# A change to a kernel

A Trainium2 kernel in Tile for eight cores. Each change is traced through the code before it is run; then its result is given, and at the end why.

## The inputs

From the reference program:

~~~python
D_MODEL = 2048
BATCH = 1
SEQ = 256
DEPTH = 2
N_EVEN = (DEPTH + 1) // 2
N_ODD = DEPTH // 2
A_KEY = 128
A_VAL = 128
A_HEADS = D_MODEL // A_VAL
A_KDIM = A_HEADS * A_KEY
A_WIDTH = A_HEADS * A_VAL
A_CHUNK = 64
A_F_MIN = 1e-6
B_HEAD_DIM = 64
B_WIDTH = D_MODEL
B_HEADS = B_WIDTH // B_HEAD_DIM
B_GROUPS = 4
B_STATE = 128
B_CONV = 4
B_CHUNK = 128
B_CONV_CH = B_WIDTH + 2 * B_GROUPS * B_STATE
EVEN_IN_SIZES = (A_KDIM, A_KDIM, A_WIDTH, A_WIDTH, B_WIDTH, B_CONV_CH, B_HEADS)
EVEN_IN = sum(EVEN_IN_SIZES)
EVEN_MIX = A_WIDTH + B_WIDTH
C_WIDTH = D_MODEL
C_KERNEL = 31
FFN_HIDDEN = -(-8 * D_MODEL // (3 * 256)) * 256
RMS_EPS = 1e-6
LN_EPS = 1e-5
kernel_name = 'hgrn2_mamba2_conformer_hybrid'
~~~

The reference program's inputs, by name, type and shape, before any split over the cores:

~~~text
x: bfloat16 [1, 256, 2048]
mix_pre_g: bfloat16 [2, 2048]
mix_post_g: bfloat16 [2, 2048]
ffn_pre_g: bfloat16 [2, 2048]
ffn_post_g: bfloat16 [2, 2048]
hgrn_lb_logits: bfloat16 [1, 2048]
even_w_in: bfloat16 [1, 2048, 13344]
hgrn_norm_g: bfloat16 [1, 2048]
ssd_conv_w: bfloat16 [1, 4, 3072]
ssd_conv_b: bfloat16 [1, 3072]
ssd_dt_bias: bfloat16 [1, 32]
ssd_a_log: bfloat16 [1, 32]
ssd_d: bfloat16 [1, 32]
ssd_norm_g: bfloat16 [1, 2048]
even_w_out: bfloat16 [1, 4096, 2048]
conf_w1: bfloat16 [1, 2048, 4096]
conf_b1: bfloat16 [1, 4096]
conf_dw_w: bfloat16 [1, 31, 2048]
conf_dw_b: bfloat16 [1, 2048]
conf_ln_g: bfloat16 [1, 2048]
conf_ln_b: bfloat16 [1, 2048]
conf_w2: bfloat16 [1, 2048, 2048]
conf_b2: bfloat16 [1, 2048]
ffn_w_gate: bfloat16 [2, 2048, 5632]
ffn_w_up: bfloat16 [2, 2048, 5632]
ffn_w_down: bfloat16 [2, 5632, 2048]
~~~

## The kernel

This version passes the check below.

~~~python
import numpy as np
import ml_dtypes
import concourse.bass as bass
from concourse import mybir
BF = mybir.dt.bfloat16
F32 = mybir.dt.float32
I32 = mybir.dt.int32
I16 = mybir.dt.int16
ALU = mybir.AluOpType
ACT = mybir.ActivationFunctionType
GROUPS = [list(range(8))]
ALL8 = ("core_a", "core_b", "hbm")
LEVELS = (4, 8, 16, 32, 64, 128)
def input_shard_spec():
    return {
        "ffn_w_gate": (None, None, ALL8),
        "ffn_w_up": (None, None, ALL8),
        "ffn_w_down": (None, ALL8, None),
        "conf_w2": (None, ALL8, None),
        "conf_dw_w": (None, None, ALL8),
        "conf_dw_b": (None, ALL8),
        "conf_ln_g": (None, ALL8),
        "conf_ln_b": (None, ALL8),
        "hgrn_norm_g": (None, ALL8),
        "ssd_norm_g": (None, ALL8),
        "ssd_dt_bias": (None, ALL8),
        "ssd_a_log": (None, ALL8),
        "ssd_d": (None, ALL8),
    }
def const_table():
    cols = {}
    parts = []
    at = 0
    def put(name, arr):
        nonlocal at
        cols[name] = (at, arr.shape[1])
        parts.append(arr.astype(np.float32).astype(ml_dtypes.bfloat16))
        at += arr.shape[1]
    i = np.arange(128)
    s, t = i[:, None], i[None, :]
    put("ident", (s == t))
    put("tri", (s <= t))
    put("sel", (s % 16 == i[None, :16]))
    put("m4", (s // 4 == t // 4) & (s <= t))
    for b in LEVELS[1:]:
        put("m%d" % b, (s // b == t // b) & (s % b < b // 2) & (t % b >= b // 2))
    return np.ascontiguousarray(np.concatenate(parts, axis=1)), cols
def kernel(tc, ins, outs):
    nc = tc.nc
    out = outs[0]
    ins = {n: v[tuple([slice(None)] * len(v.shape))] for n, v in ins.items()}
    pid = nc.partition_id()
    ctab, ccol = const_table()
    cdram = nc.inline_tensor(ctab, name="ctab")
    pair = np.zeros((8, 8), np.float32)
    for c in range(8):
        pair[c, (c // 2) * 2:(c // 2) * 2 + 2] = 1.0 / 512
    pdram = nc.inline_tensor(pair, name="pairtab")
    from contextlib import ExitStack
    es = ExitStack()
    with es:
        cp = es.enter_context(tc.sbuf_pool(name="const", bufs=1))
        wp = es.enter_context(tc.sbuf_pool(name="weights", bufs=13))
        ap_ = es.enter_context(tc.sbuf_pool(name="acts", bufs=1))
        st = es.enter_context(tc.sbuf_pool(name="small", bufs=2))
        pm = es.enter_context(tc.psum_pool(name="pmm", bufs=5))
        ps = es.enter_context(tc.psum_pool(name="psm", bufs=3))
        V, S, G, T, SY = nc.vector, nc.scalar, nc.gpsimd, nc.tensor, nc.sync
        def mmt(name="mm"):
            return pm.tile([128, 512], F32, name=name, tag="mm")
        def smt(name="sm"):
            return ps.tile([128, 512], F32, name=name, tag="sm")
        def wtile():
            return wp.tile([128, 4096], BF, name="w", tag="w")
        def rsqrt(dst, ms, n, eps, scale=1.0):
            x = st.tile([128, n], F32, name="rx_x", tag="rs_x%d" % n)
            S.activation(x[:], ms, ACT.Ln, bias=eps_ap[eps], scale=scale)
            S.activation(dst, x[:], ACT.Exp, scale=-0.5)
        eps_ap = {}
        for e_ in (1e-6, 1e-5):
            t_ = cp.tile([128, 1], F32, name="eps%d" % len(eps_ap))
            V.memset(t_[:], e_)
            eps_ap[e_] = t_[:]
        S.preload_act_table_set("natural_log_exp_and_others")
        def scratch(dtype, sizes):
            w = wtile()[:]
            if dtype == F32:
                w = w.bitcast(F32)
            o, at = [], 0
            for n in sizes:
                o.append(w[:, at:at + n])
                at += n
            return o
        xt = wtile()[:].rearrange("p (a d) -> p a d", a=2)
        xv = ins["x"][0].rearrange("(a p) d -> p a d", p=128)
        for a in range(2):
            SY.dma_start(out=xt[:, a, :], in_=xv[:, a, :])
        cst = cp.tile([128, ctab.shape[1]], BF, name="cst")
        S.dma_start(out=cst[:], in_=cdram[:, :])
        def C(name):
            a, n = ccol[name]
            return cst[:, a:a + n]
        stA = cp.tile([128, 128], BF, name="stA")
        for i, nm in enumerate(("mix_pre_g", "mix_post_g", "ffn_pre_g", "ffn_post_g")):
            S.dma_start(out=stA[32 * i:32 * i + 32, :], in_=ins[nm].rearrange("l (k p) -> (l k) p", p=128))
        w_in = ins["even_w_in"][0].rearrange("(k p) c -> p k c", p=128)
        def load_in(base, width, step=None):
            w = wtile()
            v = w[:].rearrange("p (k c) -> p k c", k=16)
            for k in range(0, 16, 8):
                SY.dma_start(out=v[:, k:k + 8, :width], in_=w_in[:, k:k + 8, bass.ds(base + pid * (step or width), width)])
            return v
        wf = load_in(2048, 256)
        wdt = cp.tile([128, 16, 4], BF, name="wdt")
        SY.dma_start(out=wdt[:], in_=w_in[:, :, bass.ds(13312 + pid * 4, 4)])
        wq = load_in(0, 256)
        wbc = wtile()[:].rearrange("p (k c) -> p k c", k=16)
        for j in range(2):
            SY.dma_start(out=wbc[:, :, j * 128:(j + 1) * 128], in_=w_in[:, :, bass.ds(12288 + 512 * j + (pid // 2) * 128, 128)])
        wxs = load_in(10240, 256)
        dtb = cp.tile([128, 4], BF, name="dtb")
        G.dma_start(out=dtb[:], in_=ins["ssd_dt_bias"].broadcast_to([128, 4]))
        alog = cp.tile([128, 4], BF, name="alog")
        G.dma_start(out=alog[:], in_=ins["ssd_a_log"].broadcast_to([128, 4]))
        dsk = cp.tile([128, 4], BF, name="dsk")
        G.dma_start(out=dsk[:], in_=ins["ssd_d"].broadcast_to([128, 4]))
        stC = cp.tile([5, 512], BF, name="stC")
        for r_, n_, nm in ((0, 4, "ssd_conv_w"), (4, 1, "ssd_conv_b")):
            src = ins[nm][0] if n_ == 4 else ins[nm]
            G.dma_start(out=stC[r_:r_ + n_, 0:256], in_=src[:, bass.ds(pid * 256, 256)])
            G.dma_start(out=stC[r_:r_ + n_, 256:384], in_=src[:, bass.ds(2048 + (pid // 2) * 128, 128)])
            G.dma_start(out=stC[r_:r_ + n_, 384:512], in_=src[:, bass.ds(2560 + (pid // 2) * 128, 128)])
        stB = cp.tile([128, 128], BF, name="stB")
        V.memset(stB[:], 0.0)
        rows = {}
        r_at = 0
        def prow(name, ap, n):
            nonlocal r_at
            rows[name] = r_at
            G.dma_start(out=stB[r_at:r_at + n, :], in_=ap)
            r_at += n
        prow("ag", ins["hgrn_norm_g"].rearrange("a (c p) -> (a c) p", p=128), 2)
        prow("bg", ins["ssd_norm_g"].rearrange("a (c p) -> (a c) p", p=128), 2)
        prow("b1a", ins["conf_b1"][0:1, bass.ds(pid * 256, 256)].rearrange("a (c p) -> (a c) p", p=128), 2)
        prow("b1g", ins["conf_b1"][0:1, bass.ds(2048 + pid * 256, 256)].rearrange("a (c p) -> (a c) p", p=128), 2)
        prow("lng", ins["conf_ln_g"].rearrange("a (c p) -> (a c) p", p=128), 2)
        prow("lnb", ins["conf_ln_b"].rearrange("a (c p) -> (a c) p", p=128), 2)
        prow("b2", ins["conf_b2"].rearrange("a (c p) -> (a c) p", p=128), 16)
        prow("dw", ins["conf_dw_w"][0].rearrange("k (c p) -> (k c) p", p=128), 62)
        assert r_at <= 128, r_at
        dwb = cp.tile([1, 256], BF, name="dwb")
        G.dma_start(out=dwb[:], in_=ins["conf_dw_b"])
        psel = cp.tile([128, 8], F32, name="psel")
        G.dma_start(out=psel[:], in_=pdram[bass.ds(pid, 1), :].broadcast_to([128, 8]))
        xo = wtile()[0:32, 0:2048]
        for a in range(2):
            G.dma_start(out=xo[16 * a:16 * a + 16, :], in_=ins["x"][0, bass.ds(pid * 16 + 128 * a, 16), :])
        wv = load_in(4096, 256)
        wz = load_in(8192, 256)
        wgt = load_in(6144, 256)
        wo_d = ins["even_w_out"][0]
        wo = []
        for j in range(2):
            w = wtile()[:].rearrange("p (k c) -> p k c", k=2)
            SY.dma_start(out=w, in_=wo_d[bass.ds(2048 * j + pid * 256, 256), :].rearrange("(k p) c -> p k c", p=128))
            wo.append(w)
        def load_ffn(l):
            g = ins["ffn_w_gate"][l].rearrange("(k p) c -> p k c", p=128)
            u = ins["ffn_w_up"][l].rearrange("(k p) c -> p k c", p=128)
            gu = []
            for j in range(2):
                pr = []
                for src in (g, u):
                    w = wtile()[:].rearrange("p (k c) -> p k c", k=16)
                    SY.dma_start(out=w, in_=src[:, :, j * 256:(j + 1) * 256])
                    pr.append(w)
                for c in range(2):
                    gu.append((pr[0][:, :, c * 128:(c + 1) * 128], pr[1][:, :, c * 128:(c + 1) * 128]))
            w = wtile()[:].rearrange("p (k c) -> p k c", k=16)
            SY.dma_start(out=w[:, :, 0:128], in_=g[:, :, 512:640])
            SY.dma_start(out=w[:, :, 128:256], in_=u[:, :, 512:640])
            gu.append((w[:, :, 0:128], w[:, :, 128:256]))
            w = wtile()[:].rearrange("p (k c) -> p k c", k=16)
            SY.dma_start(out=w[:, :, 0:64], in_=g[:, :, 640:704])
            SY.dma_start(out=w[:, :, 64:128], in_=u[:, :, 640:704])
            gu.append((w[:, :, 0:128], None))
            dn = []
            d = ins["ffn_w_down"][l]
            for j in range(2):
                w = wtile()[:].rearrange("p (k c) -> p k c", k=2)
                SY.dma_start(out=w, in_=d[j * 256:(j + 1) * 256, :].rearrange("(k p) c -> p k c", p=128))
                dn += [w[:, 0, :], w[:, 1, :]]
            w = wtile()[:].rearrange("p (k c) -> p k c", k=2)
            SY.dma_start(out=w[:, 0, :], in_=d[512:640, :])
            SY.dma_start(out=w[0:64, 1, :], in_=d[640:704, :])
            dn += [w[:, 0, :], w[0:64, 1, :]]
            return gu, dn
        idb = C("ident")
        selb = C("sel")
        trif = cp.tile([128, 128], F32, name="trif")
        V.tensor_copy(trif[:], C("tri"))
        onesM = cp.tile([128, 128], BF, name="onesM")
        V.memset(onesM[:], 1.0 / 2048)
        ones1 = cp.tile([128, 128], F32, name="ones1")
        V.memset(ones1[:], 1.0)
        onesb = cp.tile([1, 128], BF, name="onesb")
        V.memset(onesb[:], 1.0)
        u0T = wtile()[:].rearrange("p (k t) -> p k t", k=16)
        ss0 = st.tile([128, 2], F32, name="ss0")
        junk = ap_.tile([128, 2048], BF, name="junk", tag="rx", bufs=2)
        S.activation(junk[:], xt[:, 0, :], ACT.Square, accum_out=ss0[:, 0:1])
        junk2 = ap_.tile([128, 2048], BF, name="junk2", tag="rx", bufs=2)
        V.scalar_tensor_tensor(junk2[:], xt[:, 1, :], 1.0, xt[:, 1, :], ALU.mult, ALU.mult, accum_out=ss0[:, 1:2])
        pA = cp.tile([128, 128], F32, name="pA")
        pB = cp.tile([128, 128], F32, name="pB")
        def param_transpose(src, dst):
            tp = ps.tile([128, 128], BF, name="tpp", tag="sm")
            T.transpose(tp[:], src[:], idb[:])
            V.tensor_copy(dst[:], tp[:])
        param_transpose(stA, pA)
        r0 = st.tile([128, 2], F32, name="r0")
        xsc = []
        for a in range(2):
            rsqrt(r0[:, a:a + 1], ss0[:, a:a + 1], 1, 1e-6, scale=1.0 / 2048)
            xs_ = ap_.tile([128, 2048], BF, name="xscaled", tag="ut", bufs=2)
            V.tensor_scalar(xs_[:], xt[:, a, :], r0[:, a:a + 1], None, ALU.mult)
            xsc.append(xs_)
        for q in range(4):
            tp = pm.tile([128, 4, 256], BF, name="tp", tag="mm")
            for a in range(2):
                for k in range(4):
                    T.transpose(tp[:, k, a * 128:(a + 1) * 128], xsc[a][:, (q * 4 + k) * 128:(q * 4 + k + 1) * 128], idb[:])
            for k in range(4):
                kt = q * 4 + k
                if k % 2 == 0:
                    V.tensor_scalar(u0T[:, kt, :], tp[:, k, :], pA[:, kt:kt + 1], None, ALU.mult)
                else:
                    S.activation(u0T[:, kt, :], tp[:, k, :], ACT.Copy, scale=pA[:, kt:kt + 1])
        pC = cp.tile([128, 4, 5], F32, name="pC")
        tp = ps.tile([128, 4, 6], BF, name="tpp", tag="sm")
        for c in range(4):
            T.transpose(tp[:, c, 0:5], stC[:, c * 128:(c + 1) * 128], idb[0:5, 0:5])
        V.tensor_copy(pC[:], tp[:, :, 0:5])
        def gvec(which, l):
            return pA[:, which * 32 + l * 16:which * 32 + l * 16 + 16]
        def pcol(name, c=0):
            return pB[:, rows[name] + c:rows[name] + c + 1]
        cdiag = cp.tile([128, 16, 128], BF, name="cdiag")
        for k in range(4):
            for c in range(4):
                V.tensor_scalar(cdiag[:, c * 4 + k, :], idb[:], pC[:, c, k:k + 1], None, ALU.mult)
        def proj_cm(dst, w, c):
            for k in range(16):
                T.matmul(dst, lhsT=w[:, k, c * 128:(c + 1) * 128], rhs=u0T[:, k, :], start=(k == 0), stop=(k == 15))
        act_order = tc.manual_schedule(engines={mybir.EngineType.Activation})
        act_order.__enter__()
        pf = mmt("pf")
        pf2 = mmt("pf2")
        for k in range(16):
            for c, p_ in ((0, pf), (1, pf2)):
                T.matmul(p_[:, 0:256], lhsT=wf[:, k, c * 128:(c + 1) * 128], rhs=u0T[:, k, :], start=(k == 0), stop=(k == 15))
        pdt = smt("pdt")
        for a in range(2):
            for k in range(16):
                T.matmul(pdt[:, a * 4:a * 4 + 4], lhsT=u0T[:, k, a * 128:(a + 1) * 128], rhs=wdt[:, k, :], start=(k == 0), stop=(k == 15))
        pq = mmt("pq")
        for c in range(2):
            proj_cm(pq[:, c * 256:(c + 1) * 256], wq, c)
        fc, ef, nl, B = scratch(F32, [512] * 4)
        for c, p_ in ((0, pf), (1, pf2)):
            V.tensor_scalar(fc[:, c * 256:(c + 1) * 256], p_[:, 0:256], -30.0, None, ALU.max)
        S.activation(ef, fc, ACT.Exp, scale=-1.0)
        S.activation(nl, ef, ACT.Ln, bias=1.0)
        FLOOR = 13.815510557964274
        kk = ap_.tile([128, 512], BF, name="kk")
        V.tensor_tensor(fc, fc, nl, ALU.add)
        V.tensor_scalar(nl, nl, FLOOR, None, ALU.min)
        V.tensor_tensor_scan(B, ones1[:, 0:1].broadcast_to([128, 512]), nl, 0.0, ALU.mult, ALU.add)
        dx = st.tile([128, 8], F32, name="dx")
        V.tensor_tensor(dx[:].rearrange("p (a h) -> p a h", a=2), pdt[:, 0:8].rearrange("p (a h) -> p a h", a=2),
                        dtb[:].unsqueeze(1).broadcast_to([128, 2, 4]), ALU.add)
        dabs = st.tile([128, 8], F32, name="dabs")
        V.scalar_tensor_tensor(dabs[:], dx[:], -1.0, dx[:], ALU.mult, ALU.min)
        S.activation(dabs[:], dabs[:], ACT.Exp)
        S.activation(dabs[:], dabs[:], ACT.Ln, bias=1.0)
        aexp = st.tile([128, 4], F32, name="aexp")
        S.activation(aexp[:], alog[:], ACT.Exp)
        S.activation(kk[:], fc, ACT.Exp, scale=-1.0)
        dt = cp.tile([128, 2, 4], F32, name="dt")
        V.scalar_tensor_tensor(dt[:].rearrange("p a h -> p (a h)"), dx[:], 0.0, dabs[:], ALU.max, ALU.add)
        da = cp.tile([128, 2, 4], F32, name="da")
        V.tensor_tensor(da[:], dt[:], aexp[:].unsqueeze(1).broadcast_to([128, 2, 4]), ALU.mult)
        E = {}
        Es = scratch(BF, [512] * 8)
        Dl = ap_.tile([128, 512], F32, name="Dl", tag="Dl", bufs=2)
        Bv = B.rearrange("p (b m) -> p b m", m=4)
        V.tensor_tensor(Dl[:].rearrange("p (b m) -> p b m", m=4), Bv, Bv[:, :, 1:2].broadcast_to([128, 128, 4]), ALU.subtract)
        for nm, sc in (("q4", -1.0), ("k4", 1.0)):
            E[nm] = Es.pop()
            S.activation(E[nm], Dl[:], ACT.Exp, scale=sc)
        for n_, b in enumerate(LEVELS[1:] + (256,)):
            m = b // 2
            Dl = ap_.tile([128, 512], F32, name="Dl", tag="Dl", bufs=2)
            Bv = B.rearrange("p (b h m) -> p b h m", h=2, m=m)
            Dv = Dl[:].rearrange("p (b h m) -> p b h m", h=2, m=m)
            ref = Bv[:, :, 0, m - 1:m].broadcast_to([128, 512 // b, m])
            G.tensor_tensor(Dv[:, :, 0, :], Bv[:, :, 0, :], ref, ALU.subtract)
            V.tensor_tensor(Dv[:, :, 1, :], ref, Bv[:, :, 1, :], ALU.subtract)
            E[b] = Es.pop()
            S.activation(E[b], Dl[:], ACT.Exp)
        pcs = smt("pcs")
        T.matmul(pcs[:, 0:4], lhsT=trif[:], rhs=da[:, 0, :], start=True, stop=True)
        T.matmul(pcs[:, 4:8], lhsT=ones1[:, 0:128], rhs=da[:, 0, :], start=True, stop=False)
        T.matmul(pcs[:, 4:8], lhsT=trif[:], rhs=da[:, 1, :], start=False, stop=True)
        csT = cp.tile([128, 2, 4], F32, name="csT")
        V.tensor_copy(csT[:].rearrange("p a h -> p (a h)"), pcs[:, 0:8])
        L, Gm, XQ, XK = scratch(BF, [1536, 1536, 512, 512])
        L = L.rearrange("p (h c) -> p h c", h=4)
        Gm = Gm.rearrange("p (h c) -> p h c", h=4)
        for hd in range(4):
            pd = smt("pd")
            l0 = da[:, 0, hd:hd + 1].broadcast_to([128, 128])
            l1 = da[:, 1, hd:hd + 1].broadcast_to([128, 128])
            T.matmul(pd[:, 0:128], lhsT=l0, rhs=trif[:], start=True, stop=True)
            T.matmul(pd[:, 128:256], lhsT=l0, rhs=ones1[:, 0:128], start=True, stop=False)
            T.matmul(pd[:, 128:256], lhsT=l1, rhs=trif[:], start=False, stop=True)
            Dm = st.tile([128, 512], F32, name="Dm", tag="hb")
            V.tensor_scalar(Dm[:, 0:256], pd[:, 0:256], csT[:, 0, hd:hd + 1], 0.0, ALU.subtract, ALU.max)
            V.tensor_scalar(Dm[:, 256:384], pd[:, 128:256], csT[:, 1, hd:hd + 1], 0.0, ALU.subtract, ALU.max)
            S.activation(L[:, hd, :], Dm[:, 0:384], ACT.Exp, scale=-1.0)
        S.preload_act_table_set("silu_and_others")
        qs = ap_.tile([128, 512], BF, name="qs")
        S.activation(qs[:], pq[:], ACT.Silu)
        Sd = ap_.tile([128, 2, 2, 128], BF, name="Sd")
        S01 = ap_.tile([128, 2, 128], BF, name="S01")
        def score_level(b):
            if b == 4:
                V.tensor_tensor(XQ, qs[:], E["q4"], ALU.mult)
                V.tensor_tensor(XK, kk[:], E["k4"], ALU.mult)
                xk, xq = XK, XQ
            else:
                m = b // 2
                X = ap_.tile([128, 512], BF, name="X", tag="X", bufs=2)
                vw = lambda t_: t_.rearrange("p (b h m) -> p b h m", h=2, m=m)
                V.tensor_tensor(vw(X[:])[:, :, 0, :], vw(kk[:])[:, :, 0, :], vw(E[b])[:, :, 0, :], ALU.mult)
                V.tensor_tensor(vw(X[:])[:, :, 1, :], vw(qs[:])[:, :, 1, :], vw(E[b])[:, :, 1, :], ALU.mult)
                xk = xq = X[:]
            psS = smt("psS")
            if b == 256:
                for hd in range(2):
                    T.matmul(psS[:, hd * 128:(hd + 1) * 128], lhsT=xk[:, hd * 256:hd * 256 + 128], rhs=xq[:, hd * 256 + 128:hd * 256 + 256], start=True, stop=True)
                V.tensor_copy(S01[:].rearrange("p h t -> p (h t)"), psS[:, 0:256])
                return
            for j in range(4):
                T.matmul(psS[:, j * 128:(j + 1) * 128], lhsT=xk[:, j * 128:(j + 1) * 128], rhs=xq[:, j * 128:(j + 1) * 128], start=True, stop=True)
            msk = C("m%d" % b).unsqueeze(1).broadcast_to([128, 4, 128])
            Sdv = Sd[:].rearrange("p h a t -> p (h a) t")
            pv3 = psS[:].rearrange("p (j t) -> p j t", j=4)
            if b == 4:
                V.tensor_tensor(Sdv, pv3, msk, ALU.mult)
            else:
                V.copy_predicated(Sdv, msk.bitcast(I16), pv3)
        xpad = ap_.tile([128, 4, 259], BF, name="xpad")
        V.memset(xpad[:, :, 0:3], 0.0)
        xbc = ap_.tile([128, 4, 256], BF, name="xbc")
        def conv_pair(w, base):
            px = mmt("px")
            for c in range(2):
                proj_cm(px[:, c * 256:(c + 1) * 256], w, c)
            V.tensor_copy(xpad[:, base:base + 2, 3:259], px[:].rearrange("p (c t) -> p c t", c=2))
            for c in range(base, base + 2):
                pc = smt("pc")
                for k in range(4):
                    T.matmul(pc[:, 0:256], lhsT=cdiag[:, c * 4 + k, :], rhs=xpad[:, c, k:k + 256], start=(k == 0), stop=(k == 3))
                S.activation(xbc[:, c, :], pc[:, 0:256], ACT.Silu, bias=pC[:, c, 4:5])
        score_level(4)
        score_level(8)
        conv_pair(wbc, 2)
        for b in LEVELS[2:] + (256,):
            score_level(b)
        conv_pair(wxs, 0)
        vtok = ap_.tile([128, 2, 256], BF, name="vtok")
        zs = ap_.tile([128, 2, 256], BF, name="zs")
        gs = ap_.tile([128, 2, 256], BF, name="gs")
        def proj_tm(w):
            p_ = mmt("ptm")
            for a in range(2):
                for k in range(16):
                    T.matmul(p_[:, a * 256:(a + 1) * 256], lhsT=u0T[:, k, a * 128:(a + 1) * 128], rhs=w[:, k, :], start=(k == 0), stop=(k == 15))
            return p_
        BT, CT = xbc[:, 2, :], xbc[:, 3, :]
        pcb = smt("pcb")
        T.matmul(pcb[:, 0:256], lhsT=BT[:, 0:128], rhs=CT, start=True, stop=True)
        T.matmul(pcb[:, 256:384], lhsT=BT[:, 128:256], rhs=CT[:, 128:256], start=True, stop=True)
        CB = ap_.tile([128, 384], BF, name="CB")
        V.tensor_tensor(CB[:, 0:128], pcb[:, 0:128], C("tri"), ALU.mult)
        V.tensor_copy(CB[:, 128:256], pcb[:, 128:256])
        V.tensor_tensor(CB[:, 256:384], pcb[:, 256:384], C("tri"), ALU.mult)
        V.tensor_tensor(Gm[:], L[:], CB[:].unsqueeze(1).broadcast_to([128, 4, 384]), ALU.mult)
        yz, osb, xx = scratch(F32, [512, 512, 1024])
        yz = yz.rearrange("p (a c) -> p a c", a=2)
        osb = osb.rearrange("p (a c) -> p a c", a=2)
        xx = xx.bitcast(BF)
        mixT = xx[:, 0:1024].rearrange("p (c t) -> p c t", c=4)
        xtok = xx[:, 1024:1536].rearrange("p (a c) -> p a c", a=2)
        xdt = xx[:, 1536:2048].rearrange("p (a c) -> p a c", a=2)
        for a in range(2):
            tpx = ps.tile([128, 2, 128], BF, name="tpx", tag="sm")
            for c in range(2):
                T.transpose(tpx[:, c, :], xbc[:, c, a * 128:(a + 1) * 128], idb[:])
            V.tensor_copy(xtok[:, a, :], tpx[:].rearrange("p c t -> p (c t)"))
            V.tensor_tensor(xdt[:, a, :].rearrange("p (h c) -> p h c", h=4), xtok[:, a, :].rearrange("p (h c) -> p h c", h=4),
                            dt[:, a, :].unsqueeze(2).broadcast_to([128, 4, 64]), ALU.mult)
        pv = proj_tm(wv)
        V.tensor_copy(vtok[:].rearrange("p a c -> p (a c)"), pv[:])
        pz = proj_tm(wz)
        S.activation(zs[:].rearrange("p a c -> p (a c)"), pz[:], ACT.Silu)
        pg = proj_tm(wgt)
        S.activation(gs[:].rearrange("p a c -> p (a c)"), pg[:], ACT.Silu)
        S.preload_act_table_set("natural_log_exp_and_others")
        act_order.__exit__(None, None, None)
        yss = cp.tile([128, 2], F32, name="yss")
        for a in range(2):
            py = smt("py")
            for hd in range(4):
                o_ = py[:, hd * 64:(hd + 1) * 64]
                if a == 0:
                    T.matmul(o_, lhsT=Gm[:, hd, 0:128], rhs=xdt[:, 0, hd * 64:(hd + 1) * 64], start=True, stop=True)
                else:
                    T.matmul(o_, lhsT=Gm[:, hd, 128:256], rhs=xdt[:, 0, hd * 64:(hd + 1) * 64], start=True, stop=False)
                    T.matmul(o_, lhsT=Gm[:, hd, 256:384], rhs=xdt[:, 1, hd * 64:(hd + 1) * 64], start=False, stop=True)
            yd = st.tile([128, 256], F32, name="yd")
            V.tensor_tensor(yd[:].rearrange("p (h c) -> p h c", h=4), xtok[:, a, :].rearrange("p (h c) -> p h c", h=4),
                            dsk[:].unsqueeze(2).broadcast_to([128, 4, 64]), ALU.mult)
            V.tensor_tensor(yd[:], yd[:], py[:, 0:256], ALU.add)
            V.tensor_tensor(yz[:, a, :], yd[:], zs[:, a, :], ALU.mult)
            jk = st.tile([128, 256], BF, name="jk")
            S.activation(jk[:], yz[:, a, :], ACT.Square, accum_out=yss[:, a:a + 1])
        yall = cp.tile([128, 8, 2], F32, name="yall")
        def gather(dst, src, pattern="R p f -> S p R f"):
            with tc.collective(replica_groups=GROUPS, shared_outs=[dst], sems=1) as cc:
                (recv,) = cc.sems
                inc = cc.remote_dma_broadcast_einops(dst, src, remote_sem=recv, repeat=pattern)
                cc.wait_inc(recv, inc, acquire=[dst])
        gather(yall[:], yss[:])
        yms = st.tile([128, 2], F32, name="yms")
        ysel = st.tile([128, 8, 2], F32, name="ysel")
        V.tensor_tensor(ysel[:], yall[:], psel[:].unsqueeze(2).broadcast_to([128, 8, 2]), ALU.mult)
        V.tensor_reduce(yms[:], ysel[:].rearrange("p r a -> p a r"), mybir.AxisListType.X, ALU.add)
        yr = st.tile([128, 2], F32, name="yr")
        rsqrt(yr[:], yms[:], 2, 1e-6)
        def out_rows(lhs_of, rhs_list, nk, half, evac=("v", "s")):
            snd = ap_.tile([128, 2048], BF, name="snd", tag="snd", bufs=2)
            for n in range(4):
                po = mmt("po")
                for k in range(nk):
                    T.matmul(po[:], lhsT=lhs_of(k), rhs=rhs_list[k][:, n * 512:(n + 1) * 512], start=(k == 0), stop=(k == nk - 1))
                if n % 2:
                    V.tensor_copy(snd[:, n * 512:(n + 1) * 512], po[:])
                else:
                    S.copy(snd[:, n * 512:(n + 1) * 512], po[:])
            return snd
        def exchange(snd, half, l, which_post, which_pre, l_pre, bias=None, final=False):
            rx = ap_.tile([128, 2048], BF, name="rx", tag="rx", bufs=2)
            with tc.collective(replica_groups=GROUPS, shared_outs=[rx[:]], sems=1) as cc:
                (recv,) = cc.sems
                inc = cc.remote_dma_broadcast_einops(rx[:], snd[:], remote_sem=recv, rearrange="R (S p) f -> S (R p) f")
                cc.wait_inc(recv, inc, acquire=[rx[:]])
            mt = ps.tile([128, 16, 16], F32, name="mt", tag="sm")
            for k in range(16):
                T.matmul(mt[:, k, :], lhsT=rx[:, k * 128:(k + 1) * 128], rhs=selb[:], start=True, stop=True)
            m = mt[:]
            if bias is not None:
                mb = st.tile([128, 16, 16], F32, name="mb")
                V.tensor_tensor(mb[:], mt[:], bias.unsqueeze(2).broadcast_to([128, 16, 16]), ALU.add)
                m = mb[:]
            def meansq(src):
                sq = st.tile([128, 16, 16], BF, name="sq")
                S.activation(sq[:], src, ACT.Square)
                ssp = ps.tile([128, 16], F32, name="ssp", tag="sm")
                for k in range(16):
                    T.matmul(ssp[:], lhsT=onesM[:], rhs=sq[:, k, :], start=(k == 0), stop=(k == 15))
                return ssp
            def bc(r):
                return r[:].unsqueeze(1).broadcast_to([128, 16, 16])
            ssp = meansq(m)
            t1 = st.tile([128, 16, 16], F32, name="t1")
            V.tensor_tensor(t1[:], m, gvec(which_post, l).unsqueeze(2).broadcast_to([128, 16, 16]), ALU.mult)
            r = st.tile([128, 16], F32, name="rr")
            rsqrt(r[:], ssp[:], 16, 1e-6)
            V.tensor_tensor(t1[:], t1[:], bc(r), ALU.mult)
            hh = h[:, half, :, :]
            V.tensor_tensor(hh, hh, t1[:], ALU.add)
            u = st.tile([128, 16, 16], BF, name="u")
            if final:
                V.tensor_copy(u[:], hh)
            else:
                ssp = meansq(hh)
                hg = st.tile([128, 16, 16], F32, name="hg")
                V.tensor_tensor(hg[:], hh, gvec(which_pre, l_pre).unsqueeze(2).broadcast_to([128, 16, 16]), ALU.mult)
                r2 = st.tile([128, 16], F32, name="rr2")
                rsqrt(r2[:], ssp[:], 16, 1e-6)
                V.tensor_tensor(u[:], hg[:], bc(r2), ALU.mult)
            ut = ap_.tile([128, 8, 256], BF, name="ut", tag="ut", bufs=2)
            gather(ut[:], u[:].rearrange("p k t -> p (k t)"))
            return ut[:].rearrange("p r (k t) -> p r k t", k=16)
        h = cp.tile([128, 2, 16, 16], F32, name="h")
        tp = ps.tile([128, 16, 32], BF, name="tph", tag="sm")
        for k in range(16):
            T.transpose(tp[:, k, :], xo[:, k * 128:(k + 1) * 128], idb[0:32, 0:32])
        for a in range(2):
            V.tensor_copy(h[:, a, :, :], tp[:, :, a * 16:(a + 1) * 16])
        param_transpose(stB, pB)
        ddiag = cp.tile([128, 62, 128], BF, name="ddiag")
        def build_ddiag(lo, hi):
            for i in range(lo, hi):
                V.tensor_scalar(ddiag[:, i, :], idb[:], pB[:, rows["dw"] + i:rows["dw"] + i + 1], None, ALU.mult)
        uts = [None, None]
        oss = cp.tile([128, 4], F32, name="oss")
        onr = st.tile([128, 4], F32, name="onr")
        for a in range(2):
            po = smt("poh")
            for hd in range(2):
                o_ = po[:, hd * 128:(hd + 1) * 128]
                if a == 0:
                    T.matmul(o_, lhsT=Sd[:, hd, 0, :], rhs=vtok[:, 0, hd * 128:(hd + 1) * 128], start=True, stop=True)
                else:
                    T.matmul(o_, lhsT=S01[:, hd, :], rhs=vtok[:, 0, hd * 128:(hd + 1) * 128], start=True, stop=False)
                    T.matmul(o_, lhsT=Sd[:, hd, 1, :], rhs=vtok[:, 1, hd * 128:(hd + 1) * 128], start=False, stop=True)
            for hd in range(2):
                jk = st.tile([128, 128], BF, name="jk2")
                S.activation(jk[:], po[:, hd * 128:(hd + 1) * 128], ACT.Square, accum_out=oss[:, a * 2 + hd:a * 2 + hd + 1])
            V.tensor_copy(osb[:, a, :], po[:, 0:256])
        rsqrt(onr[:], oss[:], 4, 1e-6, scale=1.0 / 128)
        for a in range(2):
            on = st.tile([128, 512], BF, name="on")
            V.tensor_copy(on[:, 256:512], yz[:, a, :])
            for hd in range(2):
                V.scalar_tensor_tensor(on[:, hd * 128:(hd + 1) * 128], osb[:, a, hd * 128:(hd + 1) * 128], onr[:, a * 2 + hd:a * 2 + hd + 1],
                                       gs[:, a, hd * 128:(hd + 1) * 128], ALU.mult, ALU.mult)
            tpo = ps.tile([128, 4, 128], BF, name="tpo", tag="sm")
            for c in (2, 3, 0, 1):
                T.transpose(tpo[:, c, :], on[:, c * 128:(c + 1) * 128], idb[:])
                V.tensor_scalar(mixT[:, c, a * 128:(a + 1) * 128], tpo[:, c, :], pcol("ag" if c < 2 else "bg", c % 2), None, ALU.mult)
        for a in range(2):
            snd = ap_.tile([128, 2048], BF, name="snd", tag="snd", bufs=2)
            for n in range(4):
                cols = slice(n * 512, (n + 1) * 512)
                pb_, pa_ = mmt("pwb"), mmt("pwa")
                for j, p_ in ((1, pb_), (0, pa_)):
                    for k in range(2):
                        T.matmul(p_[:], lhsT=mixT[:, 2 * j + k, a * 128:(a + 1) * 128], rhs=wo[j][:, k, cols], start=(k == 0), stop=(k == 1))
                hb = st.tile([128, 512], F32, name="hb", tag="hb")
                S.activation(hb[:], pb_[:], ACT.Copy, scale=yr[:, a:a + 1])
                V.tensor_tensor(snd[:, cols], hb[:], pa_[:], ALU.add)
            uts[a] = exchange(snd, a, 0, 1, 2, 0)
        def sigmoid(t, x):
            S.activation(t, x, ACT.Exp, scale=-1.0)
            S.activation(t, t, ACT.Ln, bias=1.0)
            S.activation(t, t, ACT.Exp, scale=-1.0)
        def ffn(half, ut, gu, dn):
            hT = ap_.tile([128, 6, 128], BF, name="hT", tag="hT", bufs=2)
            for j in range(6):
                wg, wu = gu[j]
                pg_ = mmt("pgu")
                for i, w in enumerate((wg, wu)):
                    if w is None:
                        continue
                    for k in range(16):
                        T.matmul(pg_[:, i * 128:(i + 1) * 128], lhsT=w[:, k, :], rhs=ut[:, :, k, :], start=(k == 0), stop=(k == 15))
                n = 128 if j < 5 else 64
                up = pg_[:, 128:256] if j < 5 else pg_[64:128, 0:128]
                gc = st.tile([128, 128], F32, name="gc")
                V.tensor_scalar(gc[0:n, :], pg_[0:n, 0:128], -40.0, None, ALU.max)
                sg = st.tile([128, 128], F32, name="sg")
                sigmoid(sg[0:n, :], gc[0:n, :])
                V.tensor_tensor(gc[0:n, :], gc[0:n, :], up, ALU.mult)
                V.tensor_tensor(hT[0:n, j, :], gc[0:n, :], sg[0:n, :], ALU.mult)
            return out_rows(lambda k: hT[:, k, :] if k < 5 else hT[0:64, 5, :], dn, 6, half)
        gu, dn = load_ffn(0)
        for a in range(2):
            snd = ffn(a, uts[a], gu, dn)
            uts[a] = exchange(snd, a, 0, 3, 0, 1)
            build_ddiag(31 * a, 31 * a + 31)
        w1d = ins["conf_w1"][0].rearrange("(k p) c -> p k c", p=128)
        w1 = []
        for j in range(2):
            w = wtile()[:].rearrange("p (k c) -> p k c", k=16)
            SY.dma_start(out=w, in_=w1d[:, :, bass.ds(2048 * j + pid * 256, 256)])
            w1.append(w)
        w2 = wtile()[:].rearrange("p (k c) -> p k c", k=2)
        SY.dma_start(out=w2, in_=ins["conf_w2"][0].rearrange("(k p) c -> p k c", p=128))
        gu1, dn1 = load_ffn(1)
        cpad = ap_.tile([128, 2, 286], BF, name="cpad")
        V.memset(cpad[:, :, 0:30], 0.0)
        lst = cp.tile([128, 2, 2], F32, name="lst")
        lall = cp.tile([128, 2, 8, 2], F32, name="lall")
        for a in range(2):
            ut = uts[a]
            for c in range(2):
                pw = mmt("pw1")
                for j in range(2):
                    for k in range(16):
                        T.matmul(pw[:, j * 128:(j + 1) * 128], lhsT=w1[j][:, k, c * 128:(c + 1) * 128], rhs=ut[:, :, k, :], start=(k == 0), stop=(k == 15))
                th = st.tile([128, 128], F32, name="th")
                V.tensor_scalar(th[:], pw[:, 128:256], pcol("b1g", c), -40.0, ALU.add, ALU.max)
                sigmoid(th[:], th[:])
                V.scalar_tensor_tensor(cpad[:, c, 30 + a * 128:30 + (a + 1) * 128], pw[:, 0:128], pcol("b1a", c), th[:], ALU.add, ALU.mult)
            pcv = smt("pcv")
            for c in range(2):
                o_ = pcv[:, c * 128:(c + 1) * 128]
                T.matmul(o_, lhsT=onesb[:], rhs=dwb[:, c * 128:(c + 1) * 128], start=True, stop=False)
                for k in range(31):
                    T.matmul(o_, lhsT=cpad[:, c, a * 128 + k:a * 128 + k + 128], rhs=ddiag[:, k * 2 + c, :], start=False, stop=(k == 30))
            y = st.tile([128, 256], F32, name="yc")
            S.activation(y[:], pcv[:, 0:256], ACT.Identity, accum_out=lst[:, a, 0:1])
            jk = st.tile([128, 256], BF, name="jk")
            S.activation(jk[:], pcv[:, 0:256], ACT.Square, accum_out=lst[:, a, 1:2])
            gather(lall[:, a, :, :], lst[:, a, :])
            ls = st.tile([128, 2], F32, name="ls")
            V.tensor_reduce(ls[:], lall[:, a, :, :].rearrange("p r s -> p s r"), mybir.AxisListType.X, ALU.add)
            V.tensor_scalar(ls[:], ls[:], 1.0 / 2048, None, ALU.mult)
            var = st.tile([128, 1], F32, name="var")
            V.tensor_tensor(var[:], ls[:, 0:1], ls[:, 0:1], ALU.mult)
            V.tensor_tensor(var[:], ls[:, 1:2], var[:], ALU.subtract)
            V.tensor_scalar(var[:], var[:], 0.0, None, ALU.max)
            lr = st.tile([128, 1], F32, name="lr")
            rsqrt(lr[:], var[:], 1, 1e-5)
            yn = st.tile([128, 256], BF, name="yn")
            V.tensor_scalar(yn[:], y[:], ls[:, 0:1], lr[:], ALU.subtract, ALU.mult)
            tpc = ps.tile([128, 2, 128], BF, name="tpc", tag="sm")
            cT = st.tile([128, 2, 128], BF, name="cT")
            for c in range(2):
                T.transpose(tpc[:, c, :], yn[:, c * 128:(c + 1) * 128], idb[:])
                lx = st.tile([128, 128], F32, name="lx")
                V.tensor_scalar(lx[:], tpc[:, c, :], pcol("lng", c), pcol("lnb", c), ALU.mult, ALU.add)
                lc = st.tile([128, 128], F32, name="lc")
                V.tensor_scalar(lc[:], lx[:], -40.0, None, ALU.max)
                sigmoid(lc[:], lc[:])
                V.tensor_tensor(cT[:, c, :], lx[:], lc[:], ALU.mult)
            snd = out_rows(lambda k: cT[:, k, :], [w2[:, 0, :], w2[:, 1, :]], 2, a)
            uts[a] = exchange(snd, a, 1, 1, 2, 1, bias=pB[:, rows["b2"]:rows["b2"] + 16])
        for a in range(2):
            snd = ffn(a, uts[a], gu1, dn1)
            hf = exchange(snd, a, 1, 3, None, None, final=True)
            fin = ap_.tile([128, 2048], BF, name="fin", tag="snd", bufs=2)
            hc = wtile()[:, 0:2048].rearrange("p (k r t) -> p k r t", k=16, r=8)
            V.tensor_copy(hc[:, 0:8].rearrange("p k r t -> p r k t"), hf[:, :, 0:8, :])
            G.tensor_copy(hc[:, 8:16].rearrange("p k r t -> p r k t"), hf[:, :, 8:16, :])
            hcf = hc[:].rearrange("p k r t -> p k (r t)")
            for q in range(2):
                tpf = pm.tile([128, 8, 128], BF, name="tpf", tag="mm")
                for k in range(8):
                    T.transpose(tpf[:, k, :], hcf[:, q * 8 + k, :], idb[:])
                if q:
                    V.tensor_copy(fin[:, q * 1024:(q + 1) * 1024], tpf[:].rearrange("p k t -> p (k t)"))
                else:
                    S.copy(fin[:, q * 1024:(q + 1) * 1024], tpf[:].rearrange("p k t -> p (k t)"))
            SY.dma_start(out=out[0, a * 128:(a + 1) * 128, :], in_=fin[:])
~~~

## The check

Each version is built for the chip and then run in the instruction-level simulator with its race detector on. The run must end, and the outputs must be finite and agree with the reference within bounds. A version can fail by a data race, a semaphore race, a deadlock, NaN or inf, wrong values, a read of memory that it has not written, or a refusal by the build. The simulator fills memory that was never written with NaN and refuses most reads of bytes that still belong to an earlier tile. Tile gives a tile its slot at its first write; tiles of one tag take their slots in the order in which the code first writes them, while other ready work may be reordered; a deadlock over slots is found when the kernel is built.

## Change 1, to the kernel above

~~~diff
--- before.py
+++ after.py
@@ -167,34 +167,70 @@
         def load_ffn(l):
             g = ins["ffn_w_gate"][l].rearrange("(k p) c -> p k c", p=128)
             u = ins["ffn_w_up"][l].rearrange("(k p) c -> p k c", p=128)
-            gu = []
-            for j in range(2):
-                pr = []
-                for src in (g, u):
+            d = ins["ffn_w_down"][l]
+            gu, dn = [], []
+            def pair(j):
+                def go():
+                    pr, dm = [], []
+                    for src in (g, u):
+                        w = wtile()[:].rearrange("p (k c) -> p k c", k=16)
+                        dm.append(SY.dma_start(out=w, in_=src[:, :, j * 256:(j + 1) * 256]))
+                        pr.append(w)
+                    for c in range(2):
+                        gu.append((pr[0][:, :, c * 128:(c + 1) * 128], pr[1][:, :, c * 128:(c + 1) * 128]))
+                    return dm
+                return go
+            def last():
+                w = wtile()[:].rearrange("p (k c) -> p k c", k=16)
+                dm = [SY.dma_start(out=w[:, :, 0:128], in_=g[:, :, 512:640]),
+                      SY.dma_start(out=w[:, :, 128:256], in_=u[:, :, 512:640])]
+                gu.append((w[:, :, 0:128], w[:, :, 128:256]))
+                w = wtile()[:].rearrange("p (k c) -> p k c", k=16)
+                dm += [SY.dma_start(out=w[:, :, 0:64], in_=g[:, :, 640:704]),
+                       SY.dma_start(out=w[:, :, 64:128], in_=u[:, :, 640:704])]
+                gu.append((w[:, :, 0:128], None))
+                return dm
+            def down(j):
+                def go():
+                    w = wtile()[:].rearrange("p (k c) -> p k c", k=2)
+                    if j < 2:
+                        dm = [SY.dma_start(out=w, in_=d[j * 256:(j + 1) * 256, :].rearrange("(k p) c -> p k c", p=128))]
+                        dn.extend([w[:, 0, :], w[:, 1, :]])
+                    else:
+                        dm = [SY.dma_start(out=w[:, 0, :], in_=d[512:640, :]),
+                              SY.dma_start(out=w[0:64, 1, :], in_=d[640:704, :])]
+                        dn.extend([w[:, 0, :], w[0:64, 1, :]])
+                    return dm
+                return go
+            pending.extend([pair(0), pair(1), last, down(0), down(1), down(2)])
+            return gu, dn
+        def load_conf():
+            w1, w2 = [], []
+            w1d = ins["conf_w1"][0].rearrange("(k p) c -> p k c", p=128)
+            def first():
+                dm = []
+                for j in range(2):
                     w = wtile()[:].rearrange("p (k c) -> p k c", k=16)
-                    SY.dma_start(out=w, in_=src[:, :, j * 256:(j + 1) * 256])
-                    pr.append(w)
-                for c in range(2):
-                    gu.append((pr[0][:, :, c * 128:(c + 1) * 128], pr[1][:, :, c * 128:(c + 1) * 128]))
-            w = wtile()[:].rearrange("p (k c) -> p k c", k=16)
-            SY.dma_start(out=w[:, :, 0:128], in_=g[:, :, 512:640])
-            SY.dma_start(out=w[:, :, 128:256], in_=u[:, :, 512:640])
-            gu.append((w[:, :, 0:128], w[:, :, 128:256]))
-            w = wtile()[:].rearrange("p (k c) -> p k c", k=16)
-            SY.dma_start(out=w[:, :, 0:64], in_=g[:, :, 640:704])
-            SY.dma_start(out=w[:, :, 64:128], in_=u[:, :, 640:704])
-            gu.append((w[:, :, 0:128], None))
-            dn = []
-            d = ins["ffn_w_down"][l]
-            for j in range(2):
+                    dm.append(SY.dma_start(out=w, in_=w1d[:, :, bass.ds(2048 * j + pid * 256, 256)]))
+                    w1.append(w)
+                return dm
+            def second():
                 w = wtile()[:].rearrange("p (k c) -> p k c", k=2)
-                SY.dma_start(out=w, in_=d[j * 256:(j + 1) * 256, :].rearrange("(k p) c -> p k c", p=128))
-                dn += [w[:, 0, :], w[:, 1, :]]
-            w = wtile()[:].rearrange("p (k c) -> p k c", k=2)
-            SY.dma_start(out=w[:, 0, :], in_=d[512:640, :])
-            SY.dma_start(out=w[0:64, 1, :], in_=d[640:704, :])
-            dn += [w[:, 0, :], w[0:64, 1, :]]
-            return gu, dn
+                w2.extend([w[:, 0, :], w[:, 1, :]])
+                return [SY.dma_start(out=w, in_=ins["conf_w2"][0].rearrange("(k p) c -> p k c", p=128))]
+            pending.extend([first, second])
+            return w1, w2
+        pending = []
+        SYNC = mybir.DependencyInfo(mybir.DependencyClass.Sync, mybir.DependencyReason.SCHED_ONLY)
+        def issue(n, gate=None):
+            for _ in range(n):
+                for dm in pending.pop(0)():
+                    if gate is not None:
+                        tc.add_manual_dep(dm.ins, gate.ins.name, SYNC, reason="load window")
+        gu, dn = load_ffn(0)
+        w1, w2 = load_conf()
+        gu1, dn1 = load_ffn(1)
+        issue(3)
         idb = C("ident")
         selb = C("sel")
         trif = cp.tile([128, 128], F32, name="trif")
@@ -460,7 +496,7 @@
                 else:
                     S.copy(snd[:, n * 512:(n + 1) * 512], po[:])
             return snd
-        def exchange(snd, half, l, which_post, which_pre, l_pre, bias=None, final=False):
+        def exchange(snd, half, l, which_post, which_pre, l_pre, bias=None, final=False, loads=0):
             rx = ap_.tile([128, 2048], BF, name="rx", tag="rx", bufs=2)
             with tc.collective(replica_groups=GROUPS, shared_outs=[rx[:]], sems=1) as cc:
                 (recv,) = cc.sems
@@ -468,7 +504,8 @@
                 cc.wait_inc(recv, inc, acquire=[rx[:]])
             mt = ps.tile([128, 16, 16], F32, name="mt", tag="sm")
             for k in range(16):
-                T.matmul(mt[:, k, :], lhsT=rx[:, k * 128:(k + 1) * 128], rhs=selb[:], start=True, stop=True)
+                mm = T.matmul(mt[:, k, :], lhsT=rx[:, k * 128:(k + 1) * 128], rhs=selb[:], start=True, stop=True)
+            issue(loads, mm)
             m = mt[:]
             if bias is not None:
                 mb = st.tile([128, 16, 16], F32, name="mb")
@@ -553,12 +590,12 @@
                 hb = st.tile([128, 512], F32, name="hb", tag="hb")
                 S.activation(hb[:], pb_[:], ACT.Copy, scale=yr[:, a:a + 1])
                 V.tensor_tensor(snd[:, cols], hb[:], pa_[:], ALU.add)
-            uts[a] = exchange(snd, a, 0, 1, 2, 0)
+            uts[a] = exchange(snd, a, 0, 1, 2, 0, loads=(2, 1)[a])
         def sigmoid(t, x):
             S.activation(t, x, ACT.Exp, scale=-1.0)
             S.activation(t, t, ACT.Ln, bias=1.0)
             S.activation(t, t, ACT.Exp, scale=-1.0)
-        def ffn(half, ut, gu, dn):
+        def ffn(half, ut, gu, dn, loads=()):
             hT = ap_.tile([128, 6, 128], BF, name="hT", tag="hT", bufs=2)
             for j in range(6):
                 wg, wu = gu[j]
@@ -567,7 +604,9 @@
                     if w is None:
                         continue
                     for k in range(16):
-                        T.matmul(pg_[:, i * 128:(i + 1) * 128], lhsT=w[:, k, :], rhs=ut[:, :, k, :], start=(k == 0), stop=(k == 15))
+                        mm = T.matmul(pg_[:, i * 128:(i + 1) * 128], lhsT=w[:, k, :], rhs=ut[:, :, k, :], start=(k == 0), stop=(k == 15))
+                if j < len(loads):
+                    issue(loads[j], mm)
                 n = 128 if j < 5 else 64
                 up = pg_[:, 128:256] if j < 5 else pg_[64:128, 0:128]
                 gc = st.tile([128, 128], F32, name="gc")
@@ -577,20 +616,10 @@
                 V.tensor_tensor(gc[0:n, :], gc[0:n, :], up, ALU.mult)
                 V.tensor_tensor(hT[0:n, j, :], gc[0:n, :], sg[0:n, :], ALU.mult)
             return out_rows(lambda k: hT[:, k, :] if k < 5 else hT[0:64, 5, :], dn, 6, half)
-        gu, dn = load_ffn(0)
-        for a in range(2):
-            snd = ffn(a, uts[a], gu, dn)
-            uts[a] = exchange(snd, a, 0, 3, 0, 1)
+        for a in range(2):
+            snd = ffn(a, uts[a], gu, dn, loads=((0, 1, 0, 1), (0, 0, 0, 0, 1))[a])
+            uts[a] = exchange(snd, a, 0, 3, 0, 1, loads=(0, 1)[a])
             build_ddiag(31 * a, 31 * a + 31)
-        w1d = ins["conf_w1"][0].rearrange("(k p) c -> p k c", p=128)
-        w1 = []
-        for j in range(2):
-            w = wtile()[:].rearrange("p (k c) -> p k c", k=16)
-            SY.dma_start(out=w, in_=w1d[:, :, bass.ds(2048 * j + pid * 256, 256)])
-            w1.append(w)
-        w2 = wtile()[:].rearrange("p (k c) -> p k c", k=2)
-        SY.dma_start(out=w2, in_=ins["conf_w2"][0].rearrange("(k p) c -> p k c", p=128))
-        gu1, dn1 = load_ffn(1)
         cpad = ap_.tile([128, 2, 286], BF, name="cpad")
         V.memset(cpad[:, :, 0:30], 0.0)
         lst = cp.tile([128, 2, 2], F32, name="lst")
@@ -638,8 +667,8 @@
                 V.tensor_scalar(lc[:], lx[:], -40.0, None, ALU.max)
                 sigmoid(lc[:], lc[:])
                 V.tensor_tensor(cT[:, c, :], lx[:], lc[:], ALU.mult)
-            snd = out_rows(lambda k: cT[:, k, :], [w2[:, 0, :], w2[:, 1, :]], 2, a)
-            uts[a] = exchange(snd, a, 1, 1, 2, 1, bias=pB[:, rows["b2"]:rows["b2"] + 16])
+            snd = out_rows(lambda k: cT[:, k, :], w2, 2, a)
+            uts[a] = exchange(snd, a, 1, 1, 2, 1, bias=pB[:, rows["b2"]:rows["b2"] + 16], loads=2)
         for a in range(2):
             snd = ffn(a, uts[a], gu1, dn1)
             hf = exchange(snd, a, 1, 3, None, None, final=True)
~~~

### Trace

**Step 1. Hunks, in order.**
- Hunk 1 turns `load_ffn` into closures placed in `pending`, adds `load_conf`, `SYNC` and `issue`, and calls `issue(3)` before `idb = C("ident")`. It touches tag "w" (`bufs=13`), SY DMAs and the lists `gu`, `dn`, `w1`, `w2`.
- Hunk 2 gives `exchange` a `loads=0` argument.
- Hunk 3 names the `mt` matmul `mm` and calls `issue(loads, mm)`. It touches tag "w" and a dependency from PE to an SY DMA.
- Hunk 4 passes `loads=(2, 1)[a]` to the first exchanges.
- Hunk 5 gives `ffn` a `loads` argument.
- Hunk 6 gates loads on the gate/up matmuls of column `j`.
- Hunk 7 removes the late `load_ffn(0)`, `w1`, `w2` and `load_ffn(1)` and passes load counts.
- Hunk 8 passes the list `w2` and `loads=2`.

**Step 2. Python names and list order.** Is every entry present when the trace indexes it? `pending = []` runs before the first `load_ffn(0)`, so the closures find it. The local `pair` shadows the numpy `pair` only inside `load_ffn`, and the numpy one was already consumed by `pdram`. The queue holds 6 + 2 + 6 = 14 entries:
- `issue(3)` takes pair(0), pair(1) and last, so `gu` has 2 + 2 + 2 = 6 entries.
- The first exchanges take 2 + 1, which are down(0), down(1) and down(2), so `dn` has 6 entries before the first `ffn`.
- `ffn` half 0 with `(0, 1, 0, 1)` takes first and second, so `w1` and `w2` are filled.
- Half 1 takes pair(0) of layer 1 at j = 4, and its exchange takes pair(1).
- The conformer exchanges take last, down(0), then down(1), down(2).

The sum is 3 + 3 + 2 + 1 + 1 + 4 = 14. No `pop(0)` meets an empty list and no index runs past an end. `w2` is now a list of the two `[128, 2048]` views that `out_rows` was given before. The names close.

**Step 3. Bytes written by the moved loads.** Are the regions the same? pair(j) writes columns j*256 to (j+1)*256 of g and u into whole `[128, 16, 256]` views. `last` writes 0:128 and 128:256 of one tile, and 0:64 and 64:128 of the next. The reader `w[:, :, 0:128]` of the second tile sees exactly those bytes. down(2) writes `w[:, 0, :]` and `w[0:64, 1, :]`, and `dn[5]` reads only rows 0:64. Nothing unwritten is read.

**Step 4. Order of first writes under tag "w", up to `issue(3)`.** The tiles in code order are:
1. xt
2. wf
3. wq
4. wbc
5. wxs
6. xo
7. wv
8. wz
9. wgt
10. wo[0]
11. wo[1]

`wdt` comes from `cp`, so it does not count. `wp` has `bufs=13`, so 11 slots are taken and two are left. In the earlier code the next tiles were 12 u0T and 13 the `fc, ef, nl, B` scratch.

Now `issue(3)` stands before `u0T = wtile()...`, and each closure writes its tile by DMA at once:
- 12 and 13: pair(0) gate and up.
- 14 and 15: pair(1) gate and up.
- 16 and 17: the two tiles of `last`.
- 18: u0T, first written by `V.tensor_scalar(u0T[:, kt, :], ...)`.
- 19 onward: the scratch tiles.

**Step 5. Which slots can come free for 14 to 17?** Tiles 12 and 13 take the last two free slots. Tile 14 needs a release. The readers of xt are the `Square` into `junk`, the `scalar_tensor_tensor` into `junk2`, and the two `V.tensor_scalar(xs_[:], xt[:, a, :], ...)`. None of them reads u0T; they need only `ss0`, `r0`, the "rx" tiles and the "ut" tiles. So xt is released and tile 14 gets its slot.

Tile 15 needs a second release. Candidates:
- wf is read by `T.matmul(p_[:, 0:256], lhsT=wf..., rhs=u0T[:, k, :], ...)`, which needs u0T, tile 18.
- wq, wbc and wxs are read in `proj_cm`, with `rhs=u0T[:, k, :]`.
- wv, wz and wgt are read in `proj_tm`, with `lhsT=u0T[...]`.
- wo[0] and wo[1] are read with `mixT`, which lives in the `yz, osb, xx` scratch, a still later "w" tile.
- Tiles 12 to 14 are read in `ffn`, after the first exchanges.

**Step 6. Can xo be released early?** Its only reader is `T.transpose(tp[:, k, :], xo[...])` into `tph`, which depends on no u0T value. But `tph` has tag "sm", and before it in that tag's order stand `pdt`, `pcs`, `pd`, `psS` and others. `pdt` is written by `T.matmul(pdt[...], lhsT=u0T[...])`, so its first write waits for u0T, and `tph` comes after it in the tag order. So xo stays held. Even if it were freed, it would serve only tile 15, while 16 and 17 would still need two more slots before u0T could be placed.

**Step 7. Can u0T overtake tiles 15 to 17?** First writes under one tag follow code order; only other work may move. u0T is written after pair(1) and `last` in the code and carries the same tag "w". It therefore cannot take a slot first. The cycle is closed: tile 15 waits for a slot held by wf or a peer; that slot waits for a matmul that reads u0T; u0T waits behind tile 15. No DMA timing or engine choice changes it.

**Step 8. The remaining places.** In `exchange`, `issue(loads, mm)` makes the load DMAs depend on the sixteenth `mt` matmul, which precedes them in the trace, so that edge points forward. In `ffn`, the gate is the last matmul traced for column j; at j = 5 the loads tuple is exhausted, and `w is None` skips only the up half, so `mm` is always bound. What the builder makes of `SCHED_ONLY` together with `Sync` is not shown, and the Trainium skill does not say. If the edge adds nothing, the slot release still orders the overwrite. The new DMAs are plain 2-byte HBM to SBUF copies issued from SY, legal for that queue. No new PSUM tile or operand appears, and SBUF size is unchanged, since `wp` keeps 13 buffers.

**Step 9. Weighing.** The names, lists, regions and later gates hold. The decisive place is the ungated `issue(3)`: six weight tiles stand before u0T, while only two free slots and xt's one can be had without u0T. Three of the six, tiles 15, 16 and 17, cannot be placed. This is certain on every schedule and is met during slot allocation, before anything is simulated. The forecast is a deadlock over the "w" slots, found when the kernel is built.

Verdict before the run: it deadlocks (chance of passing: 4 in 100).

### Result

The version deadlocked.

~~~text
concourse.bass_interp.DeadlockException: Deadlock detected!
Tile w_197 (needed by I-198, InstDMACopy from kernel.py::177) is waiting for a slot of tag 'w' (without tag= or offset=, a tile's tag is its name) of pool 'weights' (bufs=13); all of that tag's slots are held by w_134, w_139, w_142, w_145, w_175, w_178, w_181, w_184, w_187, w_189, w_191, w_193, w_195.
If the tiles on a line above must be live at the same time, raise bufs= for their tag or give some of them another tag.
Core 0, ins I-200, InstDMACopy from kernel.py::185 deadlocked waiting for instruction I-198, InstDMACopy from kernel.py::177 to start in instruction I-200
Core 0, ins I-201, InstDMACopy from kernel.py::186 deadlocked waiting for instruction I-198, InstDMACopy from kernel.py::177 to start in instruction I-201
Core 0, ins I-203, InstDMACopy from kernel.py::189 deadlocked waiting for instruction I-200, InstDMACopy from kernel.py::185 to start in instruction I-203
Core 0, ins I-204, InstDMACopy from kernel.py::190 deadlocked waiting for instruction I-200, InstDMACopy from kernel.py::185 to start in instruction I-204
Core 0, ins I-244, InstTensorScalarPtr from kernel.py::272 deadlocked waiting for instruction I-203, InstDMACopy from kernel.py::189 to start in instruction I-244
Core 0, ins I-245, InstActivation from kernel.py::274 deadlocked waiting for instruction I-244, InstTensorScalarPtr from kernel.py::272 to complete in instruction I-245
Core 0, ins I-245, InstActivation from kernel.py::274 deadlocked waiting for instruction I-203, InstDMACopy from kernel.py::189 to start in instruction I-245
Core 0, ins I-246, InstTensorScalarPtr from kernel.py::272 deadlocked waiting for instruction I-245, InstActivation from kernel.py::274 to complete in instruction I-246
Core 0, ins I-246, InstTensorScalarPtr from kernel.py::272 deadlocked waiting for instruction I-203, InstDMACopy from kernel.py::189 to start in instruction I-246
[cut]
~~~

## Trying a fix

Steps 4 to 7 found this fault. By their count w_197, needed by I-198 at kernel.py::177, is tile 15, pair(1)'s up tile; the thirteen holders are tiles 2 to 14. A repair must place issue(3) after the first writes of u0T and all four scratch tiles.

~~~diff
--- before.py
+++ after.py
@@ -231,5 +231,4 @@
         w1, w2 = load_conf()
         gu1, dn1 = load_ffn(1)
-        issue(3)
         idb = C("ident")
         selb = C("sel")
@@ -456,4 +455,5 @@
         S.preload_act_table_set("natural_log_exp_and_others")
         act_order.__exit__(None, None, None)
+        issue(3)
         yss = cp.tile([128, 2], F32, name="yss")
         for a in range(2):
~~~

The six loads become tiles 17 to 22 and need nine releases at most. Eleven earlier tiles have their last reader before the new place: xt, wf, wq, wbc, wxs, wv, wz, wgt, u0T and two scratches. Later, twelve layer-0 and conformer weights fit 13 slots, and pair(0) of layer 1 takes a slot that columns 0 and 1 of half 1 release. The remaining risk is how the Sync edges with SCHED_ONLY behave. Chance of passing: 88 in 100.

The patched version passed the check.

The run confirms that the patched version builds and passes; it was not run on a chip. The patch cures the fault and keeps the later gates, giving up only the early place of six loads. The "must place" after "all four scratch tiles" in the text before the patch is too strict: none of the eleven releases the forecast lists needs the `yz, osb, xx` tile, and nine suffice. No run tested the gates alone.

## Why change 1 failed

The deciding rule is that tiles of one tag get their slots at first write, in code order, so a load that waits for a slot holds back every later tile of its tag. It comes from the check's description, and the message's chain bears it out. Before the change `gu, dn = load_ffn(0)` stood after the first two exchanges, behind u0T and all the scratch tiles.

On a chip. The build stops while the instructions are being ordered, so no program exists and nothing reaches a chip.

The trace in hindsight. The forecast was right, by the real cause. Steps 4, 5 and 7 decided it, and the message confirms tile 15 as the one stuck. Recounted: eleven tiles before the loads, six in `issue(3)`, fourteen queue entries; all hold.

Step 1 is false in its count: it goes up to "Hunk 8", but the diff has seven hunks; the `loads=(2, 1)[a]` edit and the `ffn` signature share one. Nothing rests on it.

Step 8 left `SCHED_ONLY` with `Sync` open. The patched version keeps those gates unchanged, so the build and the check accept them, though the run does not show what order they add. The trace named no second fault, and the run showed none.

To carry over. When loads are moved earlier in a pool with one shared tag, count the tiles first written before each later tile of that tag, and check that every slot they need is released by work that does not itself need a tile queued behind them.
